# A change to a kernel

A Trainium2 kernel in raw Bass. Each change is traced through the code before it is run; then its result is given, and at the end why.

## The inputs

From the reference program:

~~~python
D_MODEL = 2048
BATCH = 1
SEQ = 256
DEPTH = 1
GRID_W = 64
CTX_LEN = 256
EPS = 1e-6
N_BRANCH = 3
N_MOD = 6
N_HEADS = 16
N_KV_HEADS = 4
HEAD_DIM = 128
GROUP = N_HEADS // N_KV_HEADS
ROPE_PAIRS = HEAD_DIM // 4
ROPE_THETA = 10000.0
Q_BLOCK = 128
Q_WIDTH = N_HEADS * HEAD_DIM
KV_WIDTH = N_KV_HEADS * HEAD_DIM
LRU_WIDTH = D_MODEL
LRU_BLOCKS = 16
LRU_BLOCK = LRU_WIDTH // LRU_BLOCKS
LRU_CONV = 4
LRU_C = 8.0
SC_WIDTH = D_MODEL
SC_CONV = 3
PEER_HEADS = 8
PEER_NKEYS = 128
PEER_EXPERTS = PEER_NKEYS * PEER_NKEYS
PEER_QDIM = 256
PEER_TOPK = 16
PEER_BLOCK = 64
IN_SPLITS = (Q_WIDTH, KV_WIDTH, KV_WIDTH, LRU_WIDTH, LRU_WIDTH, SC_WIDTH, SC_WIDTH, SC_WIDTH, N_BRANCH * D_MODEL)
IN_WIDTH = Q_WIDTH + 2 * KV_WIDTH + 2 * LRU_WIDTH + 3 * SC_WIDTH + N_BRANCH * D_MODEL
kernel_name = 'hybrid_dit_gqa_rglru_shortconv_peer'
~~~

The reference program's inputs, by name, type and shape:

~~~text
x: float32 [1, 256, 2048]
c: float32 [1, 2048]
ctx: float32 [1, 256, 2048]
c_ctx: float32 [2048]
w_mod: float32 [1, 2048, 12288]
b_mod: float32 [1, 12288]
norm_mix: float32 [1, 2048]
norm_ffn: float32 [1, 2048]
w_in: float32 [1, 2048, 19456]
q_norm: float32 [1, 128]
k_norm: float32 [1, 128]
lru_conv_w: float32 [1, 4, 2048]
lru_conv_b: float32 [1, 2048]
lru_wa: float32 [1, 2, 16, 128, 128]
lru_ba: float32 [1, 2, 2048]
lru_wx: float32 [1, 2, 16, 128, 128]
lru_bx: float32 [1, 2, 2048]
lru_lambda: float32 [1, 2, 2048]
sc_conv_w: float32 [1, 3, 2048]
sc_conv_b: float32 [1, 2048]
w_o_attn: float32 [1, 2048, 2048]
w_o_lru: float32 [1, 2048, 2048]
w_o_sc: float32 [1, 2048, 2048]
w_out: float32 [1, 2048, 2048]
peer_wq: float32 [1, 2048, 2048]
peer_k1: float32 [1, 8, 128, 128]
peer_k2: float32 [1, 8, 128, 128]
peer_u: float32 [1, 16384, 2048]
peer_v: float32 [1, 16384, 2048]
~~~

## The kernel

This version passes the check below. Parts that the changes do not touch are left out, as marked.

~~~python
import itertools
import numpy as np
import concourse.bass as bass
from concourse import mybir
from contextlib import ExitStack
F32 = mybir.dt.float32
F32R = mybir.dt.float32r
U32 = mybir.dt.uint32
ALU = mybir.AluOpType
ACT = mybir.ActivationFunctionType
AX = mybir.AxisListType
P = 128
D = 2048
KT = D // P
T = 256
# ... lines 16 to 25 left out
PH, NKEYS, TOPK = 8, 128, 16
# ... lines 27 to 29 left out
SPLITS = 4
AHEAD = 5
TINY = 1e-30
LOW = -3.0e38
# ... lines 34 to 55 left out
CCW = P + 2 * T + TOPK
# ... lines 57 to 63 left out
class Steps:
    def __init__(self, sem, names, primed=False):
        self.sem, self.names, self.ahead, self.next = sem, list(names), len(names) if primed else 0, 0
        assert len(set(self.names)) == len(self.names)
    def inc(self, name):
        assert self.names[self.next % len(self.names)] == name, (name, self.names[self.next % len(self.names)])
        self.next += 1
        return self.sem, 1
    def at(self, i, name):
        return self.sem, i * len(self.names) + (self.ahead + self.names.index(name) + 1)
ARENA = 212800
def build(nc, a_stream, a_params, a_consts, a_x, a_ctx, a_gates, a_gains, a_crow, a_wmod, a_bmod, a_gffn, a_keys, a_u, a_v, out):
    ctx = ExitStack()
    with ctx:
        m_dram = nc.dram_tensor("m_rows", [4, D], F32, kind="Internal").ap()
        m_flat = m_dram.rearrange("r (c n) -> (r c) n", n=P)
        def sem(name):
            return ctx.enter_context(nc.semaphore(name))
# ... lines 82 to 97 left out
        R_HC = 65536
# ... lines 99 to 104 left out
        R_E = 180224
# ... lines 106 to 119 left out
        iota = con[:, P + 2 * T:CCW]
# ... lines 121 to 134 left out
        tt_ = sb("tt", o, [P, 2, 2 * T]); o += 4096
# ... lines 136 to 149 left out
        mr = [sb(f"mr{i}", at, [P, D]) for i, at in enumerate((R_E + 8192, R_HC + 16384, R_HC + 24576))]
# ... lines 151 to 205 left out
        rep = sb("rep", o, [P, 2 * NKEYS]); o += 1024
        cand = sb("cand", o, [P, TOPK, TOPK]); o += 1024
        crep = sb("crep", o, [P, TOPK, TOPK]); o += 1024
        oh = sb("oh", o, [P, TOPK, TOPK]); o += 1024
        dg = sb("dg", o, [P, 4, P]); o += 2048
        tv = sb("tv", o, [P, 2, TOPK]); o += 128
        ti = sb("ti", o, [P, 2, TOPK], U32); o += 128
        tif = sb("tif", o, [P, 2, TOPK]); o += 128
        ts_ = sb("ts_", o, [P, TOPK]); o += 64
        tp = sb("tp", o, [P, TOPK], U32); o += 64
        tph = sb("tph", o, [P, 2, TOPK], U32); o += 128
        tpf = sb("tpf", o, [P, 2, TOPK]); o += 128
        te = sb("te", o, [P, 2, TOPK]); o += 128
        tn = sb("tn", o, [P, 8]); o += 32
        assert o <= R_E + 16384 + 3 * WIDE * 4
        o = R_D + 2848
        idx = sb("idx", o, [P, 2, 2, TOPK], U32); o += 256
        gate = sb("gate", o, [P, 2, TOPK]); o += 128
# ... lines 224 to 230 left out
        ps = ctx.enter_context(nc.psum_tensor("ps", [P, 8, 2 * T], F32))
# ... lines 232 to 255 left out
        VM = Steps(sem("dve_mod"), ["b0", "b1", "s0", "s1"])
# ... lines 257 to 280 left out
        VK = Steps(sem("dve_keys"), ["ck", "sk0", "sk1", "cq", "sq0", "sq1", "ss", "rc", "n0", "g0", "n1", "g1"]
                   + [f"{w}{i}" for i in (2, 3) for w in ("n", "c", "s0", "s1", "a")])
# ... lines 283 to 286 left out
        VQ = Steps(sem("dve_peaks"), ["mx", "nm"])
        VP = Steps(sem("dve_norms"), ["rs", "pn"])
        VH_ = Steps(sem("dve_heads"), ["hi", "lo"])
        AS = Steps(sem("act_sc"), ["cg0", "cg1"], primed=True)
        VS = Steps(sem("dve_sc"), [w for i in (0, 1) for w in [f"cu{i}"] + [f"k{k}{b}_{i}" for k in range(SC_TAPS) for b in (0, 1)] + [f"{w}{i}" for w in ("bg", "bh", "bl")]], primed=True)
        VW = Steps(sem("dve_wout"), [f"{w}{c}{t}" for c in (0, 1) for t in (0, 1) for w in ("m", "a")], primed=True)
        VF = Steps(sem("dve_ffn"), ["g1"] + [w for t in (0, 1) for w in (f"ss{t}", f"rc{t}", f"x{t}1", f"hm{t}", f"ha{t}")] + ["acc0"])
        first_half = sem("first_half")
        AF = Steps(sem("act_ffn"), [f"sq{c}{t}" for c in range(NW - 1) for t in (0, 1)] + ["pre"]
                   + [w for t in (0, 1) for w in [f"sq{NW - 1}{t}", f"rt{t}", f"x{t}0"] + [f"h{k}_{t}" for k in range(KT)]])
        PF = Steps(sem("pe_ffn"), [f"t{k}_{t}" for t in (0, 1) for k in range(KT)])
# ... lines 298 to 304 stand in the diff
        top = [f"{w}{s}" for s in (0, 1) for w in ("ma", "ia", "mr", "mb", "ib")]
        VR = Steps(sem("dve_route"), [w + f"_{t}" for t in (0, 1) for w in top + ["cand", "ma2", "ia2", "mr2", "mb2", "ib2",
                   "fi", "nm", "hi", "lo", "fp", "o1", "p1", "e1", "o2", "p2", "e2", "idx", "rg", "gt"]])
        AG = Steps(sem("act_gelu"), ["sg0", "sg1"])
        AE = Steps(sem("act_experts"), [f"dg{t}{k}" for t in (0, 1) for k in range(TOPK)], primed=True)
        VE = Steps(sem("dve_experts"), [w for t in (0, 1) for w in [f"d{t}{k}" for k in range(TOPK)]
                   + [f"{w}{t}" for w in ("g1", "g2", "g3", "g4", "w")]], primed=True)
        VA = Steps(sem("dve_adds"), ["ac0", "ac1"], primed=True)
        PE_ = Steps(sem("pe_experts"), [f"v{t}{k}" for t in (0, 1) for k in range(TOPK)], primed=True)
        VX = Steps(sem("dve_last"), ["m", "o", "m1", "p1"] + [f"{w}{b}" for b in range(4) for w in "xo"])
# ... lines 315 to 323 left out
        PRIMED_P = [PL, PE_]
        block = ctx.enter_context(nc.Block())
        def apart(engine):
            engine.sem_inc(apart_count[engine is nc.gpsimd], 1)
        @block.sync
        def _(sp):
# ... lines 330 to 353 left out
            for h, of in ((4, 0), (6, 4), (7, 6)):
                for s in (0, 1):
                    sp.wait_ge(piece_used, 2 * (WQ0 + 2 * of + s + 1))
# ... lines 357 to 365 left out
        def _(pe):
            for st_ in PRIMED_P:
                pe.sem_inc(st_.sem, st_.ahead)
            mm = nc.tensor.matmul
            def pieces(first, turn, per, p0, n):
                for p in range(p0, p0 + n):
                    pe.wait_ge(lo_done, turn * per + 2 * (first - LRU0) + p + 1)
                    yield (p - p0) * PIECE, wh[p % SPLITS], wl[p % SPLITS]
            def proj(first, turn, p0, outs, moving, per=8, part=range(4)):
                for p in part:
                    (k0, hi, lo), = pieces(first, turn, per, p0 + p, 1)
                    for kk in range(PIECE):
                        k = p * PIECE + kk
                        started = set()
                        for blk in (0, 1):
                            cols = slice(blk * P, (blk + 1) * P)
                            for w, parts in ((hi, (0, 1)), (lo, (0,))):
                                for i, src in enumerate(moving):
                                    bank, c0 = outs(blk, i)
                                    for part_ in parts:
                                        last = mm(ps[:, bank, c0:c0 + T], w[:, kk, cols], src[part_][:, k, :],
                                                  start=(k == 0 and bank not in started), stop=(k == KT - 1), skip_group_check=True)
                                        started.add(bank)
                    last.then_inc(piece_used, 1)
            def proj_both(first, turn, p0, banks, per=8, part=range(4)):
                for p in part:
                    (k0, hi, lo), = pieces(first, turn, per, p0 + p, 1)
# ... lines 393 to 412 left out
            def wide(first, turn, per, p0, bank, src, part=range(8), still=None, free=True):
                for p in part:
                    (k0, hi, lo), = pieces(first, turn, per, p0 + p, 1)
                    hi, lo = (x[:, :, :].rearrange("p (k a) n -> p k (a n)", a=2) for x in (hi, lo))
# ... lines 417 to 446 left out
            def rows_turn(c):
                pe.wait_ge(rows_copied, 2 * (c + 1))
                if c:
                    pe.wait_ge(*VM.at(c - 1, "s0"))
# ... lines 451 to 466 left out
            for k in range(KT):
                if k == 0:
                    pe.wait_ge(*VM.at(1, "s0"))
# ... lines 470 to 508 left out
            def out_turn(n, h0, j, between=None, gated=False):
# ... lines 510 to 516 left out
                elif n == 1:
                    pe.wait_ge(*VH_.at(HEADS - 1, "lo"))
# ... lines 519 to 577 left out
            def values(hd):
                pe.wait_ge(p_stored, 2 * hd + 2)
                if hd:
                    pe.wait_ge(*VH_.at(hd - 1, "lo"))
# ... lines 582 to 611 left out
            with pe.Fori(0, NCH // 2) as i:
                for w in (0, 1):
                    pe.wait_ge(*VS.at(i - 1, f"bg{w}"))
                    for c in range(3):
                        if w == 0 and c == 2:
                            pe.wait_ge(*VO[1].at(NW - 1, "z"))
                        proj(SC0, i, 12 * w + 4 * c, lambda blk, _: (3 * w + c, blk * T), (hx,), per=24)
# ... lines 619 to 644 left out
            def last_piece(p, t, first, last_):
                pe.wait_ge(lo_done, 16 + 2 * (WO0 - LRU0) + p + 1)
                hi, lo = (wh[p % SPLITS], wl[p % SPLITS]) if p < 12 else (eh[p - 12], el[p - 12])
                hi, lo = (x[:, :, :].rearrange("p (k a) n -> p k (a n)", a=2) for x in (hi, lo))
                rows = slice(t * P, (t + 1) * P)
                for kk in (0, 1):
                    k = 2 * (p - 8) + kk
                    mm(ps[:, 2 + t, :], yf[0][:, k, rows], hi[:, kk, :], start=(first and kk == 0), stop=False)
                    mm(ps[:, 2 + t, :], yf[0][:, k, rows], lo[:, kk, :], start=False, stop=False)
                    done = mm(ps[:, 2 + t, :], yf[1][:, k, rows], hi[:, kk, :], start=False, stop=(last_ and kk == 1))
                if t:
                    done.then_inc(piece_used, 1)
                elif last_:
                    done.then_inc(first_half, 1)
            for p in range(8, 16):
                last_piece(p, 0, p == 8, p == 15)
            for p in (12, 8, 9, 10, 11):
                last_piece(p, 1, p == 12, False)
            def turned(k, t):
                if k in (0, KT // 2):
                    pe.wait_ge(*(VF.at(0, f"x{t}1") if k else AF.at(0, f"x{t}0")))
                if t == 0:
                    bank = 4 + k % 4
                    if k >= 4:
                        pe.wait_ge(*AF.at(0, f"h{k - 4}_0"))
                else:
                    bank = (4, 7, 1)[k % 3]
                    pe.wait_ge(*AF.at(0, f"h{k - 3}_1" if k >= 3 else f"h{KT - 1}_0"))
                nc.tensor.transpose(ps[:, bank, t * P:(t + 1) * P], hS[t][:, k * P:(k + 1) * P], ident).then_inc(*PF.inc(f"t{k}_{t}"))
            def first_queries(k, t):
# ... lines 675 to 677 left out
                pe.wait_ge(*AF.at(0, f"h{k}_{t}"))
# ... lines 679 to 688 left out
            def first_scores(t):
                pe.wait_ge(*(AR.at(0, "q") if t else VQ0.at(0, "q0")))
                if t == 0:
                    pe.wait_ge(keys_in, 16)
                for s in (0, 1):
                    last = mm(ps[:, 5 + t, s * NKEYS:(s + 1) * NKEYS], qT[:, 0, s, t * P:(t + 1) * P], keys[:, s, :],
                              start=(s == 0), stop=True, skip_group_check=True)
                last.then_inc(*PR.inc(f"s{t}"))
            for k in range(4):
                turned(k, 0)
            for k in range(KT):
# ... lines 700 to 710 stand in the diff
                first_queries(k, 1)
                if k + 3 < KT:
                    turned(k + 3, 1)
            first_turned(1)
            first_scores(1)
            def route(h):
                for q in (0, 1):
                    if h == 1:
                        w, in_, n = W[2 + q], arrived[2 + q], 16 * (WQ0 // RING + 1)
                    elif h < 4:
                        w, in_, n = WX[2 * h + q - 4], wx_in[2 * h + q - 4], 16
                    elif h == 5:
                        w, in_, n = WA[q], wa_in[q], 16
                    else:
                        w, in_, n = W[q], arrived[q], 16 * (WQ0 // RING + {4: 2, 6: 3, 7: 4}[h])
                    pe.wait_ge(in_, n)
                    if h > 5 and q == 0:
                        pe.wait_ge(*AR.at(h - 2, "q"))
                    for kk in range(HK):
                        k = q * HK + kk
                        for blk in (0, 1):
                            last = mm(ps[:, query_bank(h), blk * T:(blk + 1) * T], w[:, kk, blk * P:(blk + 1) * P], hT[:, k, :],
                                      start=(k == 0 and blk == 0), stop=(k == KT - 1), skip_group_check=True)
                    last.then_inc(piece_used, 2)
            def scores(h):
                pe.wait_ge(*AR.at(h, "q"))
                pe.wait_ge(*VR.at(h - 1, "ib1_1"))
                pe.wait_ge(keys_in, h * 16 + 16)
                for t in (0, 1):
                    for s in (0, 1):
                        last = mm(ps[:, 5 + t, s * NKEYS:(s + 1) * NKEYS], qT[:, h % 3, s, t * P:(t + 1) * P], keys[:, s, :],
                                  start=(s == 0), stop=True, skip_group_check=True)
                    last.then_inc(*PR.inc(f"s{t}"))
            def experts(h, t, scored=None):
                for k in range(TOPK):
# ... lines 746 to 753 left out
                    last.then_inc(*PE_.inc(f"v{t}{k}"))
# ... lines 755 to 768 left out
            route(1)
            route(2)
            scores(1)
            route(3)
            route(4)
            route(5)
            pe.wait_ge(*AR.at(3, "q"))
            for h in range(PH):
                experts(h, 0)
                if 6 <= h + 4 < PH:
                    route(h + 4)
# ... lines 780 to 783 left out
        def _(act):
            for st_ in PRIMED_A:
                act.sem_inc(st_.sem, st_.ahead)
# ... lines 787 to 797 left out
            def tiles(c):
                act.wait_ge(*VM.at(c, "s1"))
                for k in (2 * c, 2 * c + 1):
                    for w, to, at, v in SIDES:
# ... lines 802 to 807 left out
                        fn(to[0][:, k, :], x, ACT.Copy).then_inc(*AH.inc("h" + w))
# ... lines 809 to 834 left out
            def split(first, turn, per, p, slots=None):
                s, q = (p // 2) % RING, p % 2
                act.wait_ge(arrived[s], turn * (per * 2) + 16 * ((first + p // 2) // RING + 1))
# ... lines 838 to 840 left out
                act.wait_ge(piece_used, turn * per + (2 * first + p - SPLITS + 1))
# ... lines 842 to 858 left out
            def pads(j, used):
                act.wait_ge(piece_used, used)
# ... lines 861 to 866 left out
            def lru_turn(j, more):
                def gates(b):
                    for d in (0, 1):
                        for w, name in enumerate(("ba", "bx")):
                            act.wait_ge(*PL.at(j, f"g{b}{d}{'ri'[w]}"))
                            fn(ps[:, 3 + 2 * w + d, :], ps[:, 3 + 2 * w + d, :], ACT.Sigmoid,
                               bias=par[:, bass.ds(j * 2 + (PCOLS[name][0] + d * KT + b), 1)]).then_inc(*AL.inc(f"{'ri'[w]}{d}_{b}"))
                def powers(b):
                    act.wait_ge(*(VL.at(j, "sx0") if b else VL.at(j - 1, "sx1")))
                    act.wait_ge(*AL.at(j, f"i1_{b}"))
                    for d in (0, 1):
                        fn(tt_[:, d, :], ps[:, 3 + d, :], ACT.Tanh, scale=cof[:, 0, bass.ds(j * 2 + (d * KT + b), 1)])\
                            .then_inc(*AL.inc(f"t{d}_{b}"))
                    for d in (0, 1):
                        fn(aa[:, d, :], ps[:, 3 + d, :], ACT.Exp, scale=cof[:, 1, bass.ds(j * 2 + (d * KT + b), 1)])\
                            .then_inc(*AL.inc(f"e{d}_{b}"))
# ... lines 883 to 944 left out
            act.dma_start(srow[:, :], a_crow.to_broadcast([P, D])).then_inc(crow_in, 16)
# ... lines 946 to 952 left out
            for i in (0, 1):
                act.dma_start(gain[:, i, :], a_gains[i:i + 1, :].to_broadcast([P, HD])).then_inc(gains_in, 16)
# ... lines 955 to 995 left out
            for n in range(UNITS + 3):
                if n < UNITS:
                    g, u = divmod(n, 8)
                    hh, qt = divmod(u, 2)
                    act.wait_ge(*VQ.at(n, "nm"))
# ... lines 1001 to 1033 left out
            def beside(j):
# ... lines 1035 to 1037 left out
                if j == 2:
                    act.wait_ge(m_stored, 16)
                    act.dma_start(m2r[:, :], m_dram[0:1, :].to_broadcast([P, D])).then_inc(m2_in, 16)
# ... lines 1041 to 1048 left out
            act.dma_start(m4r[:, :], m_dram[2:3, :].to_broadcast([P, D])).then_inc(rows_in, 16)
            act.dma_start(gfr[:, :], a_gffn.to_broadcast([P, D])).then_inc(rows_in, 16)
# ... lines 1051 to 1053 left out
            act.dma_start(m3r[:, :], m_dram[1:2, :].to_broadcast([P, D])).then_inc(rows_in, 16)
# ... lines 1055 to 1075 left out
            def load_keys(h):
                if h:
                    act.wait_ge(*PR.at(h - 1, "s1"))
                act.dma_start(keys[:, :, :], a_keys[h].rearrange("p (s n) -> p s n", s=2)).then_inc(keys_in, 16)
            def gates(h, t):
                act.wait_ge(*VR.at(h, f"nm_{t}"))
                fn(gate[:, t, :], ts_[:, :], ACT.Exp, bias=tn[:, 0:1], accum_out=tn[:, 1:2]).then_inc(*AX_.inc(f"ex{t}"))
            load_keys(0)
            for t in (0, 1):
# ... lines 1085 to 1089 left out
                for k in range(KT):
                    act.wait_ge(*PF.at(0, f"t{k}_{t}"))
                    fn(hT[:, k, t * P:(t + 1) * P], ps[:, (4, 7, 1)[k % 3] if t else 4 + k % 4, t * P:(t + 1) * P], ACT.Identity,
                       scale=gcol[:, k:k + 1], bias=mcb[:, KT + k:KT + k + 1]).then_inc(*AF.inc(f"h{k}_{t}"))
# ... lines 1094 to 1096 left out
            act.dma_start(m5r[:, :], m_dram[3:4, :].to_broadcast([P, D])).then_inc(last_in, 16)
            def queries(h):
                act.wait_ge(piece_used, 2 * (WQ0 + 2 * h + 2))
                if h >= 3:
                    act.wait_ge(*PR.at(h - 3, "s1"))
# ... lines 1102 to 1105 left out
            def diagonals(h, t, routed=None):
                act.wait_ge(*VE.at(h, f"w{t}"))
                for k in range(TOPK):
                    n = t * TOPK + k
                    act.wait_ge(*(PE_.at(h, "v%d%d" % divmod(n - 4, TOPK)) if n >= 4 else PE_.at(h - 1, f"v1{TOPK - 4 + k}")))
# ... lines 1111 to 1141 left out
        def _(dve):
            for st_ in PRIMED_V:
                dve.sem_inc(st_.sem, st_.ahead)
            tt, tsc, stt = nc.vector.tensor_tensor, nc.vector.tensor_scalar, nc.vector.scalar_tensor_tensor
# ... lines 1146 to 1170 left out
            def mod_cols(c):
                dve.wait_ge(rows_turned, c + 1)
                got = ps[:, 4, 0:8].rearrange("p (b v) -> p b v", v=4)
                shift, scale = mcol[:, 2 * c:2 * c + 2, :], mcol[:, KT + 2 * c:KT + 2 * c + 2, :]
                wide_ = lambda x: x.unsqueeze(2).to_broadcast([P, 2, 2])
# ... lines 1176 to 1202 left out
            nc.vector.reciprocal(lm[3][:, :], lm[3][:, :]).then_inc(*V0_.inc("rz"))
# ... lines 1204 to 1208 left out
            tsc(lm[4][:, :], lm[3][:, :], 1.0 / 17, None, ALU.mult).then_inc(*V0_.inc("q0"))
            for i in range(1, 8):
                dve.wait_ge(*V0_.at(0, f"q{i - 1}"))
                stt(lm[4][:, :], lm[4][:, :], 1.0 / (17 - 2 * i), lm[3][:, :], ALU.add, ALU.mult).then_inc(*V0_.inc(f"q{i}"))
            dve.wait_ge(*V0_.at(0, "q7"))
            stt(lm[4][:, :], lm[4][:, :], 1.0, lm[2][:, :], ALU.add, ALU.mult).then_inc(*V0_.inc("s1"))
            tsc(lm[5][:, :], lm[0][:, :], 0.0, None, ALU.max).then_inc(*V0_.inc("mx"))
            dve.wait_ge(*V0_.at(0, "mx"))
            stt(lm[5][:, :], lm[4][:, :], 2.0, lm[5][:, :], ALU.mult, ALU.add).then_inc(*V0_.inc("sp"))
            dve.wait_ge(*V0_.at(0, "sp"))
            tsc(cof[:, 0, :], lm[5][:, :], 4.0, None, ALU.mult).then_inc(*V0_.inc("c4"))
            tsc(cof[:, 1, :], lm[5][:, :], -8.0, None, ALU.mult).then_inc(*V0_.inc("c8"))
# ... lines 1221 to 1226 left out
            nc.vector.reciprocal(rin0[:, :], rin0[:, :]).then_inc(*V0_.inc("rin"))
            dve.wait_ge(*V0_.at(0, "rin"))
            mod_low(3 * MP)
            for i in (2, 3):
                tsc(xs[:, i, :], xs[:, i, :], rin0[:, i:i + 1], None, ALU.mult).then_inc(*V0_.inc(f"xn{i}"))
# ... lines 1232 to 1265 left out
            def taps(j, b):
# ... lines 1267 to 1270 left out
                for k in range(LRU_TAPS):
                    wk = par[:, bass.ds(j * 2 + (PCOLS["lru_w"][0] + k * KT + b), 1)]
                    if k == 0:
                        tsc(uv, pad[:, b, :, 0:T], wk, par[:, bass.ds(j * 2 + (PCOLS["lru_b"][0] + b), 1)],
                            ALU.mult, ALU.add).then_inc(*VT.inc(f"tap{b}0"))
                    else:
                        dve.wait_ge(*VT.at(j, f"tap{b}{k - 1}"))
                        stt(uv, pad[:, b, :, k:k + T], wk, uv, ALU.mult, ALU.add).then_inc(*VT.inc(f"tap{b}{k}"))
            def driven(j, b):
                dve.wait_ge(*AL.at(j, f"i1_{b}"))
                tt(iu[:, :, :], ps[:, 5:7, :], ub[:, b:b + 1, :].to_broadcast([P, 2, 2 * T]), ALU.mult).then_inc(*VL.inc(f"iu{b}"))
            def decays(j, b):
                dve.wait_ge(*AL.at(j, f"rc{b}"))
                stt(tt_[:, :, :], tt_[:, :, :], 1.0, aa[:, :, :], ALU.add, ALU.mult).then_inc(*VL.inc(f"n1{b}"))
                dve.wait_ge(*VL.at(j, f"n1{b}"))
                stt(aa[:, :, :], tt_[:, :, :], 2.0, aa[:, :, :], ALU.subtract, ALU.mult).then_inc(*VL.inc(f"n2{b}"))
            def gelu_inner(j):
                dve.wait_ge(*AL.at(j, "gq"))
                tsc(gp[:, :], gp[:, :], GELU_A, 1.0, ALU.mult, ALU.add).then_inc(*VL.inc("gp"))
                dve.wait_ge(*VL.at(j, "gp"))
                tt(gp[:, :], gp[:, :], ps[:, 2, :], ALU.mult).then_inc(*VL.inc("gx"))
            def drives(j, b):
                dve.wait_ge(*VL.at(j, f"n2{b}"))
                tsc(tt_[:, :, :], aa[:, :, :], -2.0, -1.0, ALU.mult, ALU.add).then_inc(*VL.inc(f"a{b}"))
# ... lines 1295 to 1297 left out
            def scans(j, b):
                scan = nc.vector.tensor_tensor_scan
                dve.wait_ge(*VL.at(j, f"dr{b}"))
                scan(hf[:, :], tt_[:, 0, :], iu[:, 0, :], 0.0, ALU.mult, ALU.add).then_inc(*VL.inc(f"sf{b}"))
                scan(hb[:, T - 1::-1], tt_[:, 1, T - 1::-1], iu[:, 1, T - 1::-1], 0.0, ALU.mult, ALU.add).then_inc(*VL.inc(f"sc{b}"))
                dve.wait_ge(*VL.at(j, f"sc{b}"))
                scan(hb[:, 2 * T - 1:T - 1:-1], tt_[:, 1, 2 * T - 1:T - 1:-1], iu[:, 1, 2 * T - 1:T - 1:-1], hb[:, 0:1],
                     ALU.mult, ALU.add).then_inc(*VL.inc(f"sx{b}"))
            def lru_out(j, b):
                dve.wait_ge(*VL.at(j, f"sx{b}"))
                tt(hs[:, :], hf[:, T:2 * T], hb[:, T:2 * T], ALU.add).then_inc(*VL.inc(f"hs{b}"))
# ... lines 1309 to 1312 left out
                stt(hs[:, :], hs[:, :], -1.0, gl[:, b * T:(b + 1) * T], ALU.mult, ALU.mult).then_inc(*VL.inc(f"ly{b}"))
# ... lines 1314 to 1378 left out
            def out_turn(n, h0, j, products=(), after=None, ahead=5):
# ... lines 1380 to 1395 left out
                else:
# ... lines 1397 to 1399 left out
                    tt(yv, yv, zt[:, :, :], ALU.add).then_inc(*VO[n].inc("ya"))
# ... lines 1401 to 1408 left out
            def table(to_c, to_s, i, names):
                g_ = gain[:, i, :].rearrange("p (a s j) -> p a s j", a=2, s=2)
                tt(to_c, cosq, gain[:, i:i + 1, :].to_broadcast([P, 2, HD]), ALU.mult).then_inc(*VK.inc(names[0]))
# ... lines 1412 to 1422 left out
            def key_tile(i):
                x = kA[:, i, :]
                tt(heads4(x), heads4(ps[:, i, :]), kri[:, 4 * i:4 * i + 4].unsqueeze(2).to_broadcast([P, 4, HD]), ALU.mult).then_inc(*VK.inc(f"n{i}"))
                dve.wait_ge(*VK.at(0, f"n{i}"))
                if i < 2:
                    tt(heads4(x), heads4(x), gain[:, 1:2, :].to_broadcast([P, 4, HD]), ALU.mult).then_inc(*VK.inc(f"g{i}"))
                else:
                    tt(heads4(kP[:, 0, :]), heads4(x), cosk[:, i - 2:i - 1, :].to_broadcast([P, 4, HD]), ALU.mult).then_inc(*VK.inc(f"c{i}"))
# ... lines 1431 to 1433 left out
                    tt(x, kP[:, 0, :], kP[:, 1, :], ALU.add).then_inc(*VK.inc(f"a{i}"))
# ... lines 1435 to 1441 left out
            nc.vector.reduce_sum(kss[:, :], kQ[:, :, :].rearrange("p t (h d) -> p (t h) d", h=4), AX.X).then_inc(*VK.inc("ss"))
            low(KV0, 0, 0, 12)
            dve.wait_ge(k_rooted, 1)
            nc.vector.reciprocal(kri[:, :], kri[:, :]).then_inc(*VK.inc("rc"))
# ... lines 1446 to 1461 left out
            def q_sums(g):
                if g:
                    dve.wait_ge(q_rooted, g)
                nc.vector.reduce_sum(qss[:, :], qB[:, :, :].rearrange("p t (h d) -> p (t h) d", h=4), AX.X).then_inc(*VN.inc("ss"))
            def rope_sin(g, t):
# ... lines 1467 to 1470 left out
                tt(qA[:, t, :], qA[:, t, :], qB[:, t, :], ALU.add).then_inc(*VN.inc(f"a{t}"))
            def q_scale(g):
                dve.wait_ge(q_rooted, g + 1)
                nc.vector.reciprocal(qri[:, g % 2, :], qri[:, g % 2, :]).then_inc(*VN.inc("rc"))
                dve.wait_ge(*VN.at(g, "rc"))
                tsc(qri[:, g % 2, :], qri[:, g % 2, :], SCALE, None, ALU.mult).then_inc(*VN.inc("sc"))
# ... lines 1477 to 1487 left out
            for n in range(UNITS + 4):
                if n < UNITS:
# ... lines 1490 to 1493 left out
                    nc.vector.reduce_max(peak[:, at], ps[:, 4 + n % 2, :], AX.X).then_inc(*VQ.inc("mx"))
                    dve.wait_ge(*VQ.at(n, "mx"))
                    dve.wait_ge(*VN.at(g, "sc"))
                    tsc(bias_[:, at], peak[:, at], qri[:, g % 2, 4 * qt + hh:4 * qt + hh + 1], -1.0, ALU.mult, ALU.mult).then_inc(*VQ.inc("nm"))
                if 1 <= n < UNITS + 1:
# ... lines 1499 to 1501 left out
                    nc.vector.reciprocal(pinv[:, at], psum_[:, at]).then_inc(*VP.inc("rs"))
                    dve.wait_ge(*VP.at(m, "rs"))
                    tsc(pr[:, m % 3, :], pr[:, m % 3, :], pinv[:, at], None, ALU.mult).then_inc(*VP.inc("pn"))
# ... lines 1505 to 1509 left out
                if n >= 5 and n % 2:
                    hd = (n - 5) // 2
                    dve.wait_ge(heads_done, hd + 1)
                    nc.vector.tensor_copy(br[0][:, hd, :], ps[:, 7, 0:T]).then_inc(*VH_.inc("hi"))
                    dve.wait_ge(*VH_.at(hd, "hi"))
                    tt(br[1][:, hd, :], ps[:, 7, 0:T], br[0][:, hd, :].bitcast(F32), ALU.subtract).then_inc(*VH_.inc("lo"))
# ... lines 1516 to 1530 left out
            for i in range(NCH // 2):
                for w in (0, 1):
# ... lines 1533 to 1542 left out
                    for k in range(SC_TAPS):
                        if k:
                            dve.wait_ge(*VS.at(i, f"k{k - 1}1_{w}"))
                        for b in (0, 1):
                            wk = par[:, bass.ds(i * 4 + (PCOLS["sc_w"][0] + k * KT + 2 * w + b), 1)]
                            if k == 0:
                                tsc(cv[:, b, :], cu[:, b, 0:T], wk, par[:, bass.ds(i * 4 + (PCOLS["sc_b"][0] + 2 * w + b), 1)],
                                    ALU.mult, ALU.add).then_inc(*VS.inc(f"k0{b}_{w}"))
                            else:
                                stt(cv[:, b, :], cu[:, b, k:k + T], wk, cv[:, b, :], ALU.mult, ALU.add).then_inc(*VS.inc(f"k{k}{b}_{w}"))
# ... lines 1553 to 1564 left out
            def beside(j):
                if j == 1:
                    dve.wait_ge(brow_in, 16)
                    dve.wait_ge(*PT.at(0, "t"))
                    tt(mrows[0:MT, :], ps[0:MT, 6, 0:P], brow[0:MT, :], ALU.add).then_inc(*VB.inc("b"))
                    dve.wait_ge(products_done, MT)
                    tt(mcb[:, :], mcols[:, :], pc("b_rest", 0, MT), ALU.add).then_inc(*VB.inc("c"))
                    dve.wait_ge(*VB.at(0, "c"))
                    stt(gcol[:, :], mcb[:, 2 * KT:3 * KT], 1.0, pc("norm_ffn", 0, KT), ALU.add, ALU.mult).then_inc(*VB.inc("g"))
# ... lines 1574 to 1581 left out
            def residual(i, c, t):
                cols_ = slice(i * 1024 + c * WIDE, i * 1024 + (c + 1) * WIDE)
# ... lines 1584 to 1586 left out
                tt(x2[:, t, cols_], x2[:, t, cols_], xm[:, :], ALU.add).then_inc(*VW.inc(f"a{c}{t}"))
            for i, c, ps_ in ((0, 0, range(7, 12)), (0, 1, range(12, 20)), (1, 0, range(5, 16))):
# ... lines 1589 to 1596 left out
                if i == 0 and c == 1:
                    low(WO0, i, 16, 20)
                    dve.wait_ge(rows_in, 48)
                    stt(gfr[:, :], m4r[:, :], 1.0, gfr[:, :], ALU.add, ALU.mult).then_inc(*VF.inc("g1"))
            def mean(t):
                dve.wait_ge(*AF.at(0, f"sq{NW - 1}{t}"))
                nc.vector.reduce_sum(fst[:, t:t + 1], fsq[:, t, :], AX.X).then_inc(*VF.inc(f"ss{t}"))
            def scaled(t):
                dve.wait_ge(*AF.at(0, f"rt{t}"))
                nc.vector.reciprocal(fst[:, 4 + t:5 + t], fst[:, 2 + t:3 + t]).then_inc(*VF.inc(f"rc{t}"))
                dve.wait_ge(*VF.at(0, f"rc{t}"))
                tsc(hS[t][:, D // 2:D], x2[:, t, D // 2:D], fst[:, 4 + t:5 + t], None, ALU.mult).then_inc(*VF.inc(f"x{t}1"))
            def normed(t):
                dve.wait_ge(*AF.at(0, f"x{t}0"))
                dve.wait_ge(*VF.at(0, f"x{t}1"))
                tt(hN[t][:, :], hS[t][:, :], gfr[:, :], ALU.mult).then_inc(*VF.inc(f"hm{t}"))
                dve.wait_ge(*VF.at(0, f"hm{t}"))
                tt(hN[t][:, :], hN[t][:, :], m3r[:, :], ALU.add).then_inc(*VF.inc(f"ha{t}"))
            dve.wait_ge(first_half, 1)
            residual(1, 1, 0)
            mean(0)
            scaled(0)
            dve.wait_ge(piece_used, 2 * WQ0 - 7)
            normed(0)
            dve.wait_ge(*PQ.at(0, "a0"))
# ... lines 1622 to 1695 stand in the diff
                    n = t * TOPK + k
                    dve.wait_ge(u_in[n % NU], h * (2 * TOPK // NU * 16) + 16 * (n // NU + 1))
                    stt(U[n % NU][:, :], U[n % NU][:, :], 1.0, hN[t][:, :], ALU.mult, ALU.mult, accum_out=dot[:, t, k:k + 1])\
                        .then_inc(*VE.inc(f"d{t}{k}"))
                    if added is not None and k == 0:
                        add(*added)
                    elif k >= 1:
                        next(routed, None)
                dve.wait_ge(*VE.at(h, f"d{t}{TOPK - 1}"))
                tt(gs[:, :], dot[:, t, :], dot[:, t, :], ALU.mult).then_inc(*VE.inc(f"g1{t}"))
                dve.wait_ge(*VE.at(h, f"g1{t}"))
                tsc(gs[:, :], gs[:, :], GELU_A, 1.0, ALU.mult, ALU.add).then_inc(*VE.inc(f"g2{t}"))
                dve.wait_ge(*VE.at(h, f"g2{t}"))
                tt(gs[:, :], gs[:, :], dot[:, t, :], ALU.mult).then_inc(*VE.inc(f"g3{t}"))
                dve.wait_ge(*AG.at(h, f"sg{t}"))
                tt(gw[:, :], gw[:, :], dot[:, t, :], ALU.mult).then_inc(*VE.inc(f"g4{t}"))
                dve.wait_ge(*VE.at(h, f"g4{t}"))
                dve.wait_ge(*AE.at(h - 1, f"dg{t}{TOPK - 1}"))
                tt(wt[:, t, :], gw[:, :], gate[:, t, :], ALU.mult).then_inc(*VE.inc(f"w{t}"))
            def add(h, t, first=False):
                dve.wait_ge(*PE_.at(h, f"v{t}{TOPK - 1}"))
                rows = ps[:, 0:4, :].rearrange("p b n -> p (b n)")
                if first:
                    nc.vector.tensor_copy(acc[:, t, :], rows).then_inc(*VA.inc(f"ac{t}"))
                else:
                    tt(acc[:, t, :], acc[:, t, :], rows, ALU.add).then_inc(*VA.inc(f"ac{t}"))
            def turn(h, odd, used=True):
                dots(h, 1, route(h + 1, 0, 1 - odd, used), (h - 1, 1))
                dots(h + 1, 0, route(h + 1, 1, 1 - odd, used), (h, 0))
            def last_row(k):
                j, n = ON_DVE.index(k), TOPK + k
                dve.wait_ge(v_in[n % NV], (PH - 1) * (2 * TOPK // NV * 16) + 16 * (n // NV + 1))
# ... lines 1728 to 1745 stand in the diff
            dots(1, 0, route(1, 1, 1, False), (0, 0, True))
            for h in range(1, PH - 1):
                turn(h, h % 2)
            dots(PH - 1, 1, added=(PH - 2, 1))
            dve.wait_ge(*VE.at(PH - 1, "w1"))
            last_row(1)
            add(PH - 1, 0)
            dve.wait_ge(last_in, 16)
            dve.wait_ge(*VA.at(PH - 1, "ac0"))
# ... lines 1755 to 1757 left out
            tt(acc[:, 0, :], acc[:, 0, :], x2[:, 0, :], ALU.add).then_inc(*VX.inc("o"))
# ... lines 1759 to 1763 left out
            tt(acc[:, 1, :], acc[:, 1, :], x2[:, 1, :], ALU.add).then_inc(*VX.inc("p1"))
            for b in range(4):
                cols_ = slice(b * WIDE, (b + 1) * WIDE)
# ... lines 1767 to 1769 left out
                tt(acc[:, 1, cols_], acc[:, 1, cols_], U[0][:, cols_], ALU.add).then_inc(*VX.inc(f"o{b}"))
        @block.gpsimd
        def _(pool):
            pool.wait_ge(*VH_.at(HEADS - 1, "lo"))
            for n in range(MT):
                if n >= NM:
                    pool.wait_ge(products_done, n - NM + 1)
                pool.dma_start(mr[n % NM][:, :], a_wmod[n]).then_inc(mr_in[n % NM], 16)
            def rows_u(h, odd, t, k, first=False):
                n = t * TOPK + k
                if first and k == 0:
                    pool.wait_ge(*VI.at(0, "idx"))
                    pool.wait_ge(*PF.at(0, f"t{KT - 1}_0"))
                    pool.wait_ge(*VF.at(0, "hm0"))
                elif first and k == 1:
                    pool.wait_ge(piece_used, 2 * WQ0)
                elif first and k == 3:
                    pool.wait_ge(*VF.at(0, "hm1"))
                elif k == (8 if first else 0):
                    pool.wait_ge(*VR.at(h, f"idx_{t}"))
                pool.wait_ge(*(VE.at(h, "d%d%d" % divmod(n - NU, TOPK)) if n >= NU else VE.at(h - 1, f"d1{TOPK - NU + k}")))
                apart(pool)
                nc.gpsimd.indirect_dma_start(out=U[n % NU][:, :], out_offset=None, in_=a_u,
                                             in_offset=bass.IndirectOffsetOnAxis(ap=idx[:, odd, t, k:k + 1], axis=0)).then_inc(u_in[n % NU], 16)
            def rows_v(h, odd, t, k, last=False):
# ... lines 1795 to 1797 left out
                else:
                    pool.wait_ge(*(PE_.at(h, "v%d%d" % divmod(n - NV, TOPK)) if n >= NV else PE_.at(h - 1, f"v1{TOPK - NV + k}")))
                apart(pool)
                nc.gpsimd.indirect_dma_start(out=V[n % NV][:, :], out_offset=None, in_=a_v,
                                             in_offset=bass.IndirectOffsetOnAxis(ap=idx[:, odd, t, k:k + 1], axis=0)).then_inc(v_in[n % NV], 16)
            def turn(h, odd, more=True):
                for k in range(TOPK):
                    rows_u(h, odd, 1, k)
                    rows_v(h, odd, 0, k)
                for k in range(TOPK):
                    if more:
                        rows_u(h + 1, 1 - odd, 0, k)
                    rows_v(h, odd, 1, k, not more)
            for k in range(TOPK):
                rows_u(0, 0, 0, k, True)
                if k == 2:
                    pool.wait_ge(*VF.at(0, "ss1"))
                    rows_v(0, 0, 0, 0)
                if k == 6:
                    pool.wait_ge(*VF.at(0, "ha1"))
                    rows_v(0, 0, 0, 1)
                if k in (9, 12):
                    pool.wait_ge(piece_used, 2 * (WQ0 + 4))
# ... lines 1821 to 1829 stand in the diff
            for k in range(TOPK):
                rows_u(1, 1, 0, k)
                rows_v(0, 0, 1, k)
            for h in range(1, PH - 1):
                turn(h, h % 2)
            turn(PH - 1, 1, more=False)
def kernel(**inputs):
    import concourse.bacc as bacc
    from concourse.bass_utils import run_bass_kernel_spmd as run
# ... lines 1839 to 1852 left out
    out_of = lambda gate, w: np.concatenate([wides(a["w_in"][0][:, gate * CW // 2:gate * CW // 2 + D]), wides(w[0])], axis=1).reshape(-1, P, HK * CW)
# ... lines 1854 to 1867 left out
    keys = np.stack([a["peer_k1"][0], a["peer_k2"][0]], axis=1).transpose(0, 3, 1, 2).reshape(PH, P, 2 * NKEYS)
# ... lines 1869 to 1891 left out
~~~

## The check

Each version is built for the chip and then run in the instruction-level simulator with its race detector on. The run must end, and the outputs must be finite and agree with the reference within bounds. A version can fail by a data race, a semaphore race, a deadlock, NaN or inf, wrong values, a read of memory that it has not written, or a refusal by the build. The simulator fills memory that was never written with NaN and refuses most reads of bytes that still belong to an earlier tile.

## Change 1, to the kernel above

~~~diff
--- before.py
+++ after.py
@@ -298,7 +298,7 @@
         PQ = Steps(sem("pe_first"), ["a0", "b0", "b1"])
         VQ0 = Steps(sem("dve_first"), ["r0", "q0"])
         AQ0 = Steps(sem("act_first"), ["r1"])
-        VI = Steps(sem("dve_indices"), ["fi", "hi", "lo", "fp", "o1", "p1", "e1", "o2", "p2", "e2", "idx"])
+        VI = Steps(sem("dve_indices"), ["ma0", "ia0", "mr0", "ma1", "ia1", "mr1", "cand", "ma2", "ia2", "mr2", "fi", "hi", "lo", "fp", "o1", "p1", "e1", "o2", "p2", "e2", "idx"])
         PR = Steps(sem("pe_route"), ["s0", "s1"])
         AR = Steps(sem("act_queries"), ["q"])
         AX_ = Steps(sem("act_gates"), ["ex0", "ex1"])
@@ -700,11 +700,10 @@
                 first_queries(k, 0)
                 if k + 4 < KT:
                     turned(k + 4, 0)
-            last_piece(13, 1, False, False)
             first_turned(0)
-            last_piece(14, 1, False, False)
             first_scores(0)
-            last_piece(15, 1, False, True)
+            for p in (13, 14, 15):
+                last_piece(p, 1, False, p == 15)
             for k in range(3):
                 turned(k, 1)
             for k in range(KT):
@@ -1622,74 +1621,108 @@
             nc.vector.tensor_copy(dg[:, 0:2, :], ps[:, 0, 0:CW].rearrange("p (s n) -> p s n", s=2)).then_inc(*VQ0.inc("r0"))
             dve.wait_ge(*PQ.at(0, "b0"))
             nc.vector.tensor_copy(qT[:, 0, :, 0:P], ps[:, 2, 0:CW].rearrange("p (s n) -> p s n", s=2)).then_inc(*VQ0.inc("q0"))
-            def route(h, t, odd, used=True, early=False):
+            flat = lambda x: x[:, :, :].rearrange("p a b -> p (a b)")
+            crep8 = [flat(crep)[:, 64 * i:64 * i + 64] for i in (0, 1)]
+            def first8(src, copy, vals, inds, steps, h, ma, ia, mr_):
+                apart(dve)
+                nc.vector.max(vals[:, 0:8], src).then_inc(*steps.inc(ma))
+                dve.wait_ge(*steps.at(h, ma))
+                apart(dve)
+                nc.vector.max_index(inds[:, 0:8], vals[:, 0:8], src).then_inc(*steps.inc(ia))
+                nc.vector.match_replace(copy, vals[:, 0:8], src, LOW).then_inc(*steps.inc(mr_))
+            def next8(copy, vals, inds, h, mr_, mb, ib):
+                dve.wait_ge(*VR.at(h, mr_))
+                apart(dve)
+                nc.vector.max(vals[:, 8:16], copy).then_inc(*VR.inc(mb))
+                dve.wait_ge(*VR.at(h, mb))
+                apart(dve)
+                nc.vector.max_index(inds[:, 8:16], vals[:, 8:16], copy).then_inc(*VR.inc(ib))
+            def pair_sums(to, h, n, wide_):
+                sq_ = [P, wide_, wide_]
+                return tt(to, tv[:, 0, 0:wide_].unsqueeze(2).to_broadcast(sq_), tv[:, 1, 0:wide_].unsqueeze(1).to_broadcast(sq_), ALU.add)
+            def indices(h, t, odd, used, c, shift, at, inc, ready):
+                dve.wait_ge(*ready)
+                nw, of = c.stop - c.start, 1 << shift
+                tsc(tph[:, 0, c], tp[:, c], shift, None, ALU.logical_shift_right).then_inc(*inc("hi"))
+                tsc(tph[:, 1, c], tp[:, c], of - 1, None, ALU.bitwise_and).then_inc(*inc("lo"))
+                dve.wait_ge(*at("lo"))
+                nc.vector.tensor_copy(tpf[:, :, c], tph[:, :, c]).then_inc(*inc("fp"))
+                dve.wait_ge(*at("fp"))
+                for s in (0, 1):
+                    tt(oh[:, c, 0:of], tpf[:, s, c].unsqueeze(2).to_broadcast([P, nw, of]), iota[:, 0:of].unsqueeze(1).to_broadcast([P, nw, of]), ALU.is_equal)\
+                        .then_inc(*inc(f"o{s + 1}"))
+                    dve.wait_ge(*at(f"o{s + 1}"))
+                    tt(oh[:, c, 0:of], oh[:, c, 0:of], tif[:, s, 0:of].unsqueeze(1).to_broadcast([P, nw, of]), ALU.mult).then_inc(*inc(f"p{s + 1}"))
+                    dve.wait_ge(*at(f"p{s + 1}"))
+                    nc.vector.reduce_sum(te[:, s, c], oh[:, c, 0:of], AX.X).then_inc(*inc(f"e{s + 1}"))
+                    dve.wait_ge(*at(f"e{s + 1}"))
+                    if s == 0:
+                        yield
+                if used:
+                    dve.wait_ge(*PE_.at(h - 2, f"v{t}{TOPK - 1}"))
+                stt(idx[:, odd, t, c], te[:, 0, c], float(NKEYS), te[:, 1, c], ALU.mult, ALU.add).then_inc(*inc("idx"))
+            def gated(h, t):
+                dve.wait_ge(*AX_.at(h, f"ex{t}"))
+                nc.vector.reciprocal(tn[:, 2:3], tn[:, 1:2]).then_inc(*VR.inc(f"rg_{t}"))
+                dve.wait_ge(*VR.at(h, f"rg_{t}"))
+                tsc(gate[:, t, :], gate[:, t, :], tn[:, 2:3], None, ALU.mult).then_inc(*VR.inc(f"gt_{t}"))
+            def route(h, t, odd, used=True):
                 n = lambda x: x + f"_{t}"
                 dve.wait_ge(*PR.at(h, f"s{t}"))
-                def first8(src, copy, vals, inds, ma, ia, mr_):
-                    apart(dve)
-                    nc.vector.max(vals[:, 0:8], src).then_inc(*VR.inc(n(ma)))
-                    dve.wait_ge(*VR.at(h, n(ma)))
-                    apart(dve)
-                    nc.vector.max_index(inds[:, 0:8], vals[:, 0:8], src).then_inc(*VR.inc(n(ia)))
-                    nc.vector.match_replace(copy, vals[:, 0:8], src, LOW).then_inc(*VR.inc(n(mr_)))
-                def next8(copy, vals, inds, mr_, mb, ib):
-                    dve.wait_ge(*VR.at(h, n(mr_)))
-                    apart(dve)
-                    nc.vector.max(vals[:, 8:16], copy).then_inc(*VR.inc(n(mb)))
-                    dve.wait_ge(*VR.at(h, n(mb)))
-                    apart(dve)
-                    nc.vector.max_index(inds[:, 8:16], vals[:, 8:16], copy).then_inc(*VR.inc(n(ib)))
                 for s in (0, 1):
                     part = slice(s * NKEYS, (s + 1) * NKEYS)
-                    first8(ps[:, 5 + t, part], rep[:, part], tv[:, s, :], ti[:, s, :], f"ma{s}", f"ia{s}", f"mr{s}")
+                    first8(ps[:, 5 + t, part], rep[:, part], tv[:, s, :], ti[:, s, :], VR, h, n(f"ma{s}"), n(f"ia{s}"), n(f"mr{s}"))
                     yield
-                    next8(rep[:, part], tv[:, s, :], ti[:, s, :], f"mr{s}", f"mb{s}", f"ib{s}")
+                    next8(rep[:, part], tv[:, s, :], ti[:, s, :], h, n(f"mr{s}"), n(f"mb{s}"), n(f"ib{s}"))
                     yield
                 dve.wait_ge(*VR.at(h, n("ib1")))
-                sq_ = [P, TOPK, TOPK]
-                tt(cand[:, :, :], tv[:, 0, :].unsqueeze(2).to_broadcast(sq_), tv[:, 1, :].unsqueeze(1).to_broadcast(sq_), ALU.add)\
-                    .then_inc(*VR.inc(n("cand")))
+                pair_sums(cand[:, :, :], h, n, TOPK).then_inc(*VR.inc(n("cand")))
                 yield
                 dve.wait_ge(*VR.at(h, n("cand")))
-                flat = lambda x: x[:, :, :].rearrange("p a b -> p (a b)")
-                first8(flat(cand), flat(crep), ts_, tp, "ma2", "ia2", "mr2")
+                first8(flat(cand), flat(crep), ts_, tp, VR, h, n("ma2"), n("ia2"), n("mr2"))
                 yield
-                def indices(c, at, inc, ready):
-                    dve.wait_ge(*ready)
-                    nw = c.stop - c.start
-                    tsc(tph[:, 0, c], tp[:, c], 4, None, ALU.logical_shift_right).then_inc(*inc("hi"))
-                    tsc(tph[:, 1, c], tp[:, c], TOPK - 1, None, ALU.bitwise_and).then_inc(*inc("lo"))
-                    dve.wait_ge(*at("lo"))
-                    nc.vector.tensor_copy(tpf[:, :, c], tph[:, :, c]).then_inc(*inc("fp"))
-                    dve.wait_ge(*at("fp"))
-                    for s in (0, 1):
-                        tt(oh[:, c, :], tpf[:, s, c].unsqueeze(2).to_broadcast([P, nw, TOPK]), iota.unsqueeze(1).to_broadcast([P, nw, TOPK]), ALU.is_equal)\
-                            .then_inc(*inc(f"o{s + 1}"))
-                        dve.wait_ge(*at(f"o{s + 1}"))
-                        tt(oh[:, c, :], oh[:, c, :], tif[:, s, :].unsqueeze(1).to_broadcast([P, nw, TOPK]), ALU.mult).then_inc(*inc(f"p{s + 1}"))
-                        dve.wait_ge(*at(f"p{s + 1}"))
-                        nc.vector.reduce_sum(te[:, s, c], oh[:, c, :], AX.X).then_inc(*inc(f"e{s + 1}"))
-                        dve.wait_ge(*at(f"e{s + 1}"))
-                        if s == 0:
-                            yield
-                    if used:
-                        dve.wait_ge(*PE_.at(h - 2, f"v{t}{TOPK - 1}"))
-                    stt(idx[:, odd, t, c], te[:, 0, c], float(NKEYS), te[:, 1, c], ALU.mult, ALU.add).then_inc(*inc("idx"))
-                if early:
-                    nc.vector.tensor_copy(tif[:, :, :], ti[:, :, :]).then_inc(*VI.inc("fi"))
-                    dve.wait_ge(*VI.at(0, "fi"))
-                    yield from indices(slice(0, 8), lambda w: VI.at(0, w), VI.inc, VR.at(h, n("ia2")))
-                    yield
-                next8(flat(crep), ts_, tp, "mr2", "mb2", "ib2")
+                next8(flat(crep), ts_, tp, h, n("mr2"), n("mb2"), n("ib2"))
                 nc.vector.tensor_copy(tif[:, :, :], ti[:, :, :]).then_inc(*VR.inc(n("fi")))
                 tsc(tn[:, 0:1], ts_[:, 0:1], -1.0, None, ALU.mult).then_inc(*VR.inc(n("nm")))
                 yield
-                yield from indices(slice(8 if early else 0, TOPK), lambda w: VR.at(h, n(w)), lambda w: VR.inc(n(w)), VR.at(h, n("ib2")))
+                yield from indices(h, t, odd, used, slice(0, TOPK), 4, lambda w: VR.at(h, n(w)), lambda w: VR.inc(n(w)), VR.at(h, n("ib2")))
                 yield
-                dve.wait_ge(*AX_.at(h, f"ex{t}"))
-                nc.vector.reciprocal(tn[:, 2:3], tn[:, 1:2]).then_inc(*VR.inc(n("rg")))
-                dve.wait_ge(*VR.at(h, n("rg")))
-                tsc(gate[:, t, :], gate[:, t, :], tn[:, 2:3], None, ALU.mult).then_inc(*VR.inc(n("gt")))
+                gated(h, t)
+            def first_eight():
+                dve.wait_ge(*PR.at(0, "s0"))
+                for s in (0, 1):
+                    part = slice(s * NKEYS, (s + 1) * NKEYS)
+                    first8(ps[:, 5, part], rep[:, part], tv[:, s, :], ti[:, s, :], VI, 0, f"ma{s}", f"ia{s}", f"mr{s}")
+                dve.wait_ge(*VI.at(0, "mr1"))
+                pair_sums(crep8[0].rearrange("p (a b) -> p a b", a=8), 0, None, 8).then_inc(*VI.inc("cand"))
+                dve.wait_ge(*VI.at(0, "cand"))
+                first8(crep8[0], crep8[1], ts_, tp, VI, 0, "ma2", "ia2", "mr2")
+                nc.vector.tensor_copy(tif[:, :, 0:8], ti[:, :, 0:8]).then_inc(*VI.inc("fi"))
+                dve.wait_ge(*VI.at(0, "fi"))
+                for _ in indices(0, 0, 0, False, slice(0, 8), 3, lambda w: VI.at(0, w), VI.inc, VI.at(0, "ia2")):
+                    pass
+            def next_eight():
+                n = lambda x: x + "_0"
+                for s in (0, 1):
+                    part = slice(s * NKEYS, (s + 1) * NKEYS)
+                    dve.wait_ge(*(VR.at(0, n("ib0")) if s else VI.at(0, "idx")))
+                    for w in ("ma", "ia", "mr"):
+                        dve.sem_inc(*VR.inc(n(f"{w}{s}")))
+                    next8(rep[:, part], tv[:, s, :], ti[:, s, :], 0, n(f"mr{s}"), n(f"mb{s}"), n(f"ib{s}"))
+                    yield
+                dve.wait_ge(*VR.at(0, n("ib1")))
+                pair_sums(cand[:, :, :], 0, n, TOPK).then_inc(*VR.inc(n("cand")))
+                dve.wait_ge(*VR.at(0, n("cand")))
+                for w in ("ma2", "ia2"):
+                    dve.sem_inc(*VR.inc(n(w)))
+                nc.vector.tensor_copy(cand[:, 0:8, 0:8], crep8[1].rearrange("p (a b) -> p a b", a=8)).then_inc(*VR.inc(n("mr2")))
+                next8(flat(cand), ts_, tp, 0, n("mr2"), n("mb2"), n("ib2"))
+                nc.vector.tensor_copy(tif[:, :, :], ti[:, :, :]).then_inc(*VR.inc(n("fi")))
+                tsc(tn[:, 0:1], ts_[:, 0:1], -1.0, None, ALU.mult).then_inc(*VR.inc(n("nm")))
+                yield
+                yield from indices(0, 0, 0, False, slice(8, TOPK), 4, lambda w: VR.at(0, n(w)), lambda w: VR.inc(n(w)), VR.at(0, n("ib2")))
+                yield
+                gated(0, 0)
             def dots(h, t, routed=(), added=None):
                 routed = iter(routed)
                 for k in range(TOPK):
@@ -1728,18 +1761,17 @@
                 if j:
                     dve.wait_ge(last_dve, j)
                 stt(acc[:, 1, :], V[n % NV][:, :], wt[:, 1, k:k + 1], acc[:, 1, :], ALU.mult, ALU.add).then_inc(last_dve, 1)
-            first = route(0, 0, 0, False, True)
-            for _ in range(8):
-                next(first)
+            first_eight()
             dve.wait_ge(piece_used, 2 * WQ0)
             residual(1, 1, 1)
-            next(first)
+            rest = next_eight()
+            next(rest)
             mean(1)
-            next(first)
+            next(rest)
             scaled(1)
-            next(first)
+            next(rest)
             normed(1)
-            dots(0, 0, itertools.chain(first, route(0, 1, 0, False)))
+            dots(0, 0, itertools.chain(rest, route(0, 1, 0, False)))
             dots(0, 1, route(1, 0, 1, False))
             dve.wait_ge(piece_used, 2 * (WQ0 + 12))
             nc.vector.memset(acc[:, 1, :], 0.0).then_inc(*VF.inc("acc0"))
@@ -1821,9 +1853,9 @@
                     rows_v(0, 0, 0, k // 3 - 1)
             for k in range(TOPK):
                 rows_u(0, 0, 1, k)
-                if k == 0:
+                if k == 1:
                     pool.wait_ge(piece_used, 2 * (WQ0 + 8))
-                if k in (0, 2, 4, 6):
+                if k in (1, 3, 5, 7):
                     rows_v(0, 0, 0, 4 + k // 2)
                 if k >= NV:
                     rows_v(0, 0, 0, k)
~~~

### Trace

1. The diff, hunk by hunk.
 - `VI` grows from 11 to 21 names.
 - PE: `last_piece` 13 and 14 (bank 3, `piece_used`) move from around `first_turned(0)` to after `first_scores(0)` (bank 5).
 - DVE: `first8`, `next8`, `pair_sums`, `indices` and `gated` are lifted out of `route`. `early` disappears. `first_eight` and `next_eight` are new for h=0, t=0. They use `rep`, `crep` (two 64-wide parts), `cand`, `tv`, `ti`, `tif`, `tp`, `oh`, `idx`, and `VI`/`VR`, with `dve.sem_inc` filling skipped names.
 - DVE driver: `first_eight()` runs before `residual(1, 1, 1)`. The three `next` calls now come after residual, mean and scaled.
 - Pool: the `piece_used` wait and rows_v 4..7 move from k=0,2,4,6 to k=1,3,5,7.

2. Do the increments follow the `Steps` lists? `first_eight` emits ma0 ia0 mr0 ma1 ia1 mr1 cand ma2 ia2 mr2 fi, then `indices` emits hi lo fp o1 p1 e1 o2 p2 e2 idx. That is 21 in order. `next_eight` emits ma0 ia0 mr0 (sem_inc), mb0 ib0, ma1 ia1 mr1, mb1 ib1, cand, ma2 ia2, mr2, mb2 ib2, fi, nm, hi..idx, rg, gt. That is the `_0` half of `VR` exactly, so every `VR.at` elsewhere keeps its value.

3. Can a sequencer increment satisfy a wait early? A sequencer increment does not wait for engine work.
 - s=0: `VI.at(0, "idx")` (21) is awaited first. VR goes 0 to 3, then `mb0` makes 4 and `ib0` 5.
 - s=1: `VR.at(0, ib0)` (5) is awaited, then three make 8, and mb1 and ib1 make 10.
 - ma2/ia2: cand (11) is awaited, then 13. The copy makes 14, which `next8` awaits.
 At each point nothing from VR is in flight, so one order only is possible.

4. Same-engine hazards in `first_eight`. A VectorE read of data just written needs a semaphore, as the Trainium skill says under "The DRAIN you can't avoid". `max` to `max_index` is covered by `ma`. `pair_sums` reads `tv` after `mr1` (6), which includes both maxima. `first8(crep8[0], crep8[1], ...)` follows the cand wait. The copy of `ti` 0:8 follows `mr1`. `indices` awaits ia2, lo, fp, o, p and e in turn before `idx`. Each read has its wait.

5. `next_eight` hazards. `rep` was written by VI mr0/mr1, covered by VI idx. `tv` 8:16 is written after the 8x8 sums were read. `cand` sums finish (11) before the 8x8 corner is overwritten. `crep8[1]` was completed before VI idx. `max` over `cand` waits for mr2 (14). `tif` is rewritten only after its VI readers ended, and `lo` (20) covers `fi` (17) before `p1` reads it. This closes.

6. Is the arithmetic the same? An entry (a, b) of the sorted pair table has at least (a+1)(b+1)-1 entries no smaller, so the best eight have (a+1)(b+1) ≤ 8, hence a, b ≤ 7: the corner suffices. Index in the corner is 8a+b, decoded by shift 3 and mask 7, with `tif[:, s, 0:8]` and `iota[:, 0:8]`. The second eight come from 16-wide `cand` with the first eight replaced by LOW, decoded by shift 4 and mask 15, into columns 8:16. Both match. Row order is the same in both layouts, so ties keep the flat order except across the corner edge. Shapes: `crep8[0]` as [P,8,8], `oh[:, 0:8, 0:8]`, `oh[:, 8:16, 0:16]`. All are SBUF operands of VectorE.

7. Generator trips. `next_eight` yields 5 times: three before `dots`, two in it. `route(0,1)` yields 9. In `dots(0,0)`, calls at k=1..15 give 15. Calls 1 and 2 take the remaining yields, call 3 runs `gated(0,0)` and the first route part, call 6 gives ib1_1, call 11 gives idx_1 and call 12 ends it. 12 ≤ 15, so `VR` is complete before `route(1,0)`.

8. Deadlock through `nm_0`? It now follows `scaled(1)`, which awaits ACT's `rt1`. If ACT ran `gates(0, 0)` before `rt1` there would be a cycle. `gates` call sites are in left-out lines. The printed t loop holds the squares, root and h steps, and AF's list puts rt1 straight after h15_0 on ACT. Nothing printed puts an Exp between them, but this stays open.

9. Pool. k==0 needs VI idx, k==8 needs VR idx_0 (call 2, needing rows 0..2 only), and rows_u(0,0,1,0) needs idx_1 (call 11, rows 0..11 already issued). The `piece_used` wait at 2*(WQ0+8) needs PE `route(3)`, which sits behind `scores(1)` and so ib1_1 at call 6. No cycle appears. rows_v indices are 4+k//2 for k=1,3,5,7 → 4,5,6,7, then k ≥ NV; the set is unchanged. Slots 4..7 still follow the wait at k=1. rows_u at k=1 loses the wait ahead of it only in appearance: the old wait was placed after rows_u(…,0), and reused U slots are guarded by `VE.at(h, d…)`.

10. PE reorder: what did PR s0 imply before? Pieces 13 and 14 were done. Now DVE writes `rep`, `crep`, `tv` and the pool may load U[0] while they still read `eh`/`el`[1], [2] and `yf`. U[0] waits for PF t15_0 and hm0, the last readers of hS[0]. If U[0] lies on hS[0], which `scaled(0)` wrote before any of these pieces was awaited, it clears them. U[1] waits for 2*WQ0. `yf` and piece 15 already ran beside these writes. Scratch against `eh`/`el`[1..2]: the addresses are left out. `dg`, in the same block, was already written without waiting for 13.

11. PSUM. Pieces 13..15 use bank 3; DVE reads bank 5 meanwhile. `residual(1,1,1)` still waits for 2*WQ0. `turned(k,1)` uses 4, 7 and 1. Bank 5 is rewritten by `scores(1)` after ib1_1. No shared bank among the printed accesses.

12. Must `rep` survive residual's `xm`? It is now read after it, where before only `crep`, `tp` and `ti` were. The addresses are left out; these tiles are allocated side by side.

13. Weighing: no printed line fails. The riskiest new access is the early scratch write beside pieces 13 and 14, whose addresses are not printed, then `rep` living across the residual. The sequencer increments are closed by `dve.wait_ge(*(VR.at(0, n("ib0")) if s else VI.at(0, "idx")))`. A pass is expected; a data race is the likeliest alternative.

Verdict before the run: it passes the check (chance of passing: 75 in 100).

### Result

The version passed the check. It also gave the right result on a Trainium2 chip.

## Why change 1 passed

A near version failed with a data race:

~~~text
RaceCondition: Single-core race (core 0)
WRITE(cand_180) without proper synchronization with prior op WRITE(cand_180) which is DVE instruction #1349, but this WRITE is only synchronized with DVE instructions through #1347.
Prior Instruction I-12349 : DVE TensorTensor wait:S[dve_route]>=10 out=[dt.float32@cand_180_set:[[256, 128], [1, 256]]] in=[dt.float32@tv_184_set:[[32, 128], [1, 16], [0, 16]], dt.float32@tv_184_set+16:[[32, 128], [0, 16], [1, 16]]] op=AluOpType.add  update:S[dve_route]++1
[cut]
~~~

From that version to this one:

~~~diff
--- before.py
+++ after.py
@@ -1706,4 +1706,5 @@
                 for s in (0, 1):
                     part = slice(s * NKEYS, (s + 1) * NKEYS)
+                    dve.wait_ge(*(VR.at(0, n("ib0")) if s else VI.at(0, "idx")))
                     for w in ("ma", "ia", "mr"):
                         dve.sem_inc(*VR.inc(n(f"{w}{s}")))
@@ -1712,7 +1713,7 @@
                 dve.wait_ge(*VR.at(0, n("ib1")))
                 pair_sums(cand[:, :, :], 0, n, TOPK).then_inc(*VR.inc(n("cand")))
+                dve.wait_ge(*VR.at(0, n("cand")))
                 for w in ("ma2", "ia2"):
                     dve.sem_inc(*VR.inc(n(w)))
-                dve.wait_ge(*VR.at(0, n("cand")))
                 nc.vector.tensor_copy(cand[:, 0:8, 0:8], crep8[1].rearrange("p (a b) -> p a b", a=8)).then_inc(*VR.inc(n("mr2")))
                 next8(flat(cand), ts_, tp, 0, n("mr2"), n("mb2"), n("ib2"))
~~~

The easiest place to break is `next_eight`. It fills skipped `VR` names with `dve.sem_inc`, and such an increment does not wait for VectorE work.

The near version waited for `ib1` (10), issued `pair_sums` into `cand`, then added two for `ma2` and `ia2`, and only then waited for `cand` (11). Those two bring 10 to 12 with the sums unfinished, so the wait proved nothing. The copy into `cand[:, 0:8, 0:8]` could then overlap the `TensorTensor`. The message names exactly that: the prior op is #1349, waiting `S[dve_route]>=10` and writing `cand`, while the later write is synchronized only through #1347. That the later write is this `tensor_copy` is likely; the message does not print it.

Here `dve.wait_ge(*VR.at(0, n("cand")))` precedes the two increments. At that point only the sums can raise the count from 10 to 11. The increments make 13, the copy makes 14, and `next8` waits for 14.

The rule comes from the code's counting and the message. The Trainium skill adds that sequencer work does not wait for engine completion and that DRAIN does not make same-engine data safe.

The other added wait, `VR.at(0, n("ib0")) if s else VI.at(0, "idx")`, keeps the earlier increments apart from pending ones. Its necessity alone was not run.

The trace in hindsight. The forecast was right. Step 3 decided it: `cand` (11) is awaited, two increments make 13, the copy makes 14. Step 13, though, credits the `ib0`/`idx` wait for the sequencer increments; the message's pair is closed by the `cand` wait.

Step 12 is false in "only `crep`, `tp` and `ti` were". The old code after the residual read `crep`, `ti` and also `ts_[:, 0:1]`, while the `tp` entries it read were written afterwards. The new code also carries `rep` and `tv`.

Step 8 is false in "straight after h15_0": the `AF` list has `sq{NW - 1}1` between `h15_0` and `rt1`. Step 9 is false in "only in appearance": the old wait stood after `rows_u(0, 0, 1, 0)` and so ahead of `rows_u(0, 0, 1, 1)`, which the new order issues before the wait. Its slot is still guarded by the `VE.at` wait inside `rows_u`.

Steps 8, 10 and 12 rested on left-out call sites, waits or addresses, including the claim in step 10 about `dg` and piece 13. The pass settles these for the simulator: no deadlock from the later `nm_0`, no reported race or damaged scratch. The chip run separately gave the right result.

To carry over. When sequencer increments stand in for skipped steps of a counting semaphore, check that they cannot meet a wait meant for a pending engine increment: awaiting that increment before them rules it out, and a wait placed after them for a value that does not count them can be met by the stand-ins while the engine's write is still in flight.
